# A change to a kernel

A Trainium2 kernel in Tile. Each change is traced through the code before it is run; then its result is given, and at the end why.

## The inputs

From the reference program:

~~~python
D_MODEL = 1024
BATCH = 1
SEQ = 256
DEPTH = 2
N_A = (DEPTH + 1) // 2
N_B = DEPTH // 2
HEAD_DIM = 64
A_GROUPS = 3
A_HEADS_PER_GROUP = 5
A_HEADS = A_GROUPS * A_HEADS_PER_GROUP
A_WIDTH = A_HEADS * HEAD_DIM
DILATED_PATTERNS = ((128, 1), (512, 4), (2048, 16))
QUERY_BLOCK = 128
ROT_DIM = HEAD_DIM // 4
ROPE_THETA = 500000.0
NEG_INF = -1e30
CHUNK = 128
GMLP_HALF = 2 * D_MODEL
GMLP_GROUPS = 8
N_EXPERT_GROUPS = 4
EXPERTS_PER_GROUP = 4
N_EXPERTS = N_EXPERT_GROUPS * EXPERTS_PER_GROUP
TOP_K_INNER = 2
D_EXPERT = 256
EPS = 1e-6
kernel_name = "hybrid_dilated_attn_gmlp_hmoe_encoder"
_drawn_inputs = setup_inputs
def setup_inputs(seed: int = 0) -> dict:
    key = jax.random.key(seed)
    ks = jax.random.split(key, 24)
    f32 = jnp.float32
    def nrm(k, shape, fan_in, s=1.0):
        return jax.random.normal(k, shape, f32) * (s * fan_in ** -0.5)
    def gain(k, shape):
        return 1.0 + 0.02 * jax.random.normal(k, shape, f32)
    D = D_MODEL
    return {
        "x": jax.random.normal(ks[0], (BATCH, SEQ, D), f32),
        "c": jax.random.normal(ks[1], (BATCH, D), f32),
        "norm_mix": gain(ks[2], (DEPTH, D)),
        "norm_ffn": gain(ks[3], (DEPTH, D)),
        "w_ada": nrm(ks[4], (DEPTH, D, 6 * D), D, 0.5),
        "b_ada": 0.01 * jax.random.normal(ks[5], (DEPTH, 6 * D), f32),
        "a_w_qkv": nrm(ks[6], (N_A, D, 3 * A_WIDTH), D),
        "a_w_o": nrm(ks[7], (N_A, A_WIDTH, D), A_WIDTH),
        "b_w_in": nrm(ks[8], (N_B, D, 2 * GMLP_HALF), D),
        "b_v_gain": gain(ks[9], (N_B, GMLP_HALF)),
        "b_w_s": nrm(ks[10], (N_B, GMLP_GROUPS, CHUNK, CHUNK), CHUNK),
        "b_b_s": 1.0 + 0.01 * jax.random.normal(ks[11], (N_B, GMLP_GROUPS, CHUNK), f32),
        "b_w_o": nrm(ks[12], (N_B, GMLP_HALF, D), GMLP_HALF),
        "r_w_group": nrm(ks[13], (DEPTH, D, N_EXPERT_GROUPS), D),
        "r_b_group": 0.01 * jax.random.normal(ks[14], (DEPTH, N_EXPERT_GROUPS), f32),
        "r_w_expert": nrm(ks[15], (DEPTH, N_EXPERT_GROUPS, D, EXPERTS_PER_GROUP), D),
        "r_b_expert": 0.01 * jax.random.normal(ks[16], (DEPTH, N_EXPERT_GROUPS, EXPERTS_PER_GROUP), f32),
        "e_w_gate": nrm(ks[17], (DEPTH, N_EXPERTS, D, D_EXPERT), D),
        "e_w_up": nrm(ks[18], (DEPTH, N_EXPERTS, D, D_EXPERT), D),
        "e_w_down": nrm(ks[19], (DEPTH, N_EXPERTS, D_EXPERT, D), D_EXPERT),
        "final_norm": gain(ks[20], (D,)),
    }
def setup_inputs(seed=0):
    import zlib
    import numpy as np
    out = dict(_drawn_inputs(seed))
    spreads = {}
    factors = {'norm_mix': 4.728,
     'norm_ffn': 3.771,
     'b_ada': 2.864,
     'b_v_gain': 8.0,
     'b_b_s': 8.0,
     'r_b_group': 5.013,
     'r_b_expert': 8.0,
     'final_norm': 2.951}
    for name, (base, spread) in spreads.items():
        noise = np.random.default_rng([zlib.crc32(name.encode()), seed]).standard_normal(out[name].shape)
        drawn = base * np.exp(spread * noise) if base else spread * noise
        out[name] = __import__('jax').numpy.asarray(drawn.astype(out[name].dtype))
    for name, factor in factors.items():
        out[name] = (out[name] * factor).astype(out[name].dtype)
    return out
~~~

## The kernel

This version passes the check below. Parts that the changes do not touch are left out, as marked.

~~~python
from contextlib import ExitStack
import concourse.bass as bass
import concourse.tile as tile
from concourse import mybir
from concourse._compat import with_exitstack
F32 = mybir.dt.float32
F32R = mybir.dt.float32r
BF16 = mybir.dt.bfloat16
I32 = mybir.dt.int32
U32 = mybir.dt.uint32
AF = mybir.ActivationFunctionType
OP = mybir.AluOpType
AX = mybir.AxisListType
PSUM = bass.MemoryType.PSUM
P = 128
D = 1024
T = 256
DC = D // P
NB = T // P
NH = 15
HD = 64
NE = 16
CAP = 64
# ... lines 24 to 29 stand in the diff
def encoder(ctx: ExitStack, tc: tile.TileContext, a: dict, out: bass.AP, dbg=None):
# ... lines 31 to 42 stand in the diff
        return t
    def bank(name, shape=(P, 512)):
        return ps.tile(list(shape), F32, name=name, tag="b", bufs=4)
    def bank2(name, shape=(P, 1024)):
        return ps.tile(list(shape), F32, name=name, tag="s", bufs=2)
    mm = nc.tensor.matmul
    V, S, G = nc.vector, nc.scalar, nc.gpsimd
    def rows(src, n):
        return bass.AP(tensor=src.tensor, offset=src.offset, ap=[[0, P], [1, n]])
    X = [const.tile([P, D], F32, name=f"X{b}") for b in range(NB)]
    cact = const.tile([P, D], F32, name="cact")
    for b in range(NB):
        nc.sync.dma_start(X[b], a["x"][b * P:(b + 1) * P, :])
    nc.scalar.dma_start(cact, rows(a["c"], D))
    cst = const.tile([P, C_N], F32, name="cst")
    nc.scalar.dma_start(cst, a["cst"])
    cols = const.tile([P, K_N], F32, name="cols")
    nc.scalar.dma_start(cols, a["cols"])
    wr = const.tile([P, 2, DC, 32], F32, name="wr")
# ... lines 62 to 64 left out
    ident = cst[:, C_ID:C_ID + P]
    iota = cst[:, C_IOTA:C_IOTA + CAP]
    iota4 = cst[:, C_I4:C_I4 + 4]
    junk = const.tile([P, D], BF16, name="junk")
    nhalf = const.tile([P, 1], F32, name="nhalf")
# ... lines 70 to 74 left out
    zeros = const.tile([P, 512], BF16, name="zeros")
# ... lines 76 to 95 left out
    def gains(l, f, j0, j1):
# ... lines 97 to 102 left out
        for j in [slice(j0, j1)]:
# ... lines 104 to 106 left out
            V.tensor_tensor(b[:, j], modc[l][:, o(sh)], cols[:, o(kb + sh)], op=OP.add)
    def row_gate(l, f):
        c0 = 40 if f else 16
        col = sm.tile([P, DC], F32, name="gcol")
        V.tensor_tensor(col, modc[l][:, c0:c0 + 8], cols[:, K_B + 48 * l + c0:K_B + 48 * l + c0 + 8], op=OP.add)
        g = const.tile([P, D], F32, name=f"gt{l}{f}", tag="gt", bufs=2)
        for h in range(2):
            p = bank("pgt", (P, 4, P))
            for j in range(4):
                nc.tensor.transpose(p[:, j, :], col[:, 4 * h + j:4 * h + j + 1].to_broadcast([P, P]), ident)
            S.activation(g[:, h * 512:(h + 1) * 512], p.rearrange("p a b -> p (a b)"), AF.Copy)
        gt[l, f] = g
    def ada(n):
        for _ in range(n):
            if ada_next[0] >= 48:
                return
            l, i = divmod(ada_next[0], 24)
            ada_next[0] += 1
            w = load("wada", a["w_ada"][l, i])
            for h, c in enumerate(ada_cols(l, i)):
                V.scalar_tensor_tensor(junk, w[:, h * D:(h + 1) * D], 1.0, cact, op0=OP.mult, op1=OP.mult,
# ... lines 128 to 147 stand in the diff
            p = bank("ptr", (P, 4, P))
# ... lines 149 to 250 stand in the diff
            for g in range(3):
                i = 3 * h + g
# ... lines 253 to 269 stand in the diff
                PT[h] = big("PT", (P, 6, T))
            e = prob.pop(s)
            for u in range(2):
                p = bank("pP", (P, 3, P))
# ... lines 274 to 284 stand in the diff
                c = i // 2
                if i % 2 == 0:
                    pav[c] = bank("pav", (P, T))
                r = slice((i % 2) * HD, (i % 2) * HD + HD)
                for kb in range(NB):
                    mm(pav[c][r, :], VV[:, kb, i * HD:(i + 1) * HD], PT[h][:, 2 * POS[g] + kb, :],
# ... lines 291 to 433 stand in the diff
        xlo = big("xlo", (P, NB, D), F32R)
        hT = big("hT", (P, DC, T))
        for b in range(NB):
            r = rstd_of(X[b], b)
            V.tensor_scalar_mul(xnf[:, b, :], X[b], r)
            def evac(b, h, p):
                for j in range(4):
                    k = 4 * h + j
                    o = hT[:, k, b * P:(b + 1) * P]
                    if j % 2:
                        S.activation(o, p[:, j, :], AF.Identity, bias=bb[:, k:k + 1], scale=g[:, k:k + 1])
                    else:
                        V.tensor_scalar(o, p[:, j, :], g[:, k:k + 1], bb[:, k:k + 1], op0=OP.mult, op1=OP.add)
            transpose_rows(xnf[:, b, :], b, evac)
        for b in range(NB):
            S.activation(xhi[:, b, :], xnf[:, b, :], AF.Copy)
            G.tensor_tensor(xlo[:, b, :], xnf[:, b, :], xhi[:, b, :].bitcast(F32), op=OP.subtract)
        pl = bank("pl", (P, T))
        for k in range(DC):
# ... lines 453 to 459 stand in the diff
            nc.tensor.transpose(pt[:, b, :], lt[:, b * P:(b + 1) * P], ident)
        L = sm.tile([P, NB, 32], F32, name="L", bufs=1)
        V.tensor_reduce(L, pt.rearrange("p b (t c) -> p b c t", t=4), axis=AX.X, op=OP.add)
        rbl = rb[:, None, 20 * l:20 * l + 20].to_broadcast([P, NB, 20])
        V.tensor_tensor(LG[:, :, 0:4], L[:, :, 0:4], rbl[:, :, 0:4], op=OP.add)
        V.tensor_tensor(L[:, :, 4:20], L[:, :, 4:20], rbl[:, :, 4:20], op=OP.add)
        m8 = sm.tile([P, 2, NB, 8], F32, name="m8", bufs=1)
        i8 = sm.tile([P, 2, NB, 8], U32, name="i8", bufs=1)
        for b in range(NB):
            V.max(m8[:, 0, b, :], LG[:, b, :])
        for b in range(NB):
            V.max_index(i8[:, 0, b, :], m8[:, 0, b, :], LG[:, b, :])
        fi = sm.tile([P, 3, NB], F32, name="fi", bufs=1)
        V.tensor_copy(fi[:, 0, :], i8[:, 0, :, 0])
        ohg = sm.tile([P, NB, 4], F32, name="ohg", bufs=1)
        i4 = iota4[:, None, :].to_broadcast([P, NB, 4])
        V.tensor_tensor(ohg, i4, fi[:, 0, :, None].to_broadcast([P, NB, 4]), op=OP.is_equal)
        tmp = sm.tile([P, NB, 4, 4], F32, name="tmp", bufs=1)
        for b in range(NB):
            V.tensor_tensor(tmp[:, b], L[:, b, 4:20].rearrange("p (g e) -> p e g", e=4),
                            ohg[:, b, None, :].to_broadcast([P, 4, 4]), op=OP.mult)
# ... lines 481 to 501 left out
        V.tensor_tensor(rk, pr, af, op=OP.mult)
# ... lines 503 to 540 left out
        V.scalar_tensor_tensor(nx, mc[:, 0, :], 3 * CAP + 0.5, mc[:, 1, :], op0=OP.is_gt, op1=OP.add)
        self_ = sel.rearrange("p b e c -> p b (e c)")
        sgf = sg.rearrange("p b e c -> p b (e c)")
        xeT, wts, pgu = {}, {}, {}
        def gather(q, part=None):
            if not part:
                xeT[q] = big("xeT", (P, DC, T))
            for h in range(4) if part is None else (2 * part, 2 * part + 1):
                p = bank("pg", (P, 2, T))
                for u in range(2):
                    d = 2 * h + u
                    for b in range(NB):
                        for xi, x_ in enumerate((xhi, xlo)):
                            mm(p[:, u, :], x_[:, b, d * P:(d + 1) * P], self_[:, b, q * T:(q + 1) * T],
                               start=(b == 0 and xi == 0), stop=(b == 1 and xi == 1), skip_group_check=True)
                for u in range(2):
                    d = 2 * h + u
                    if u:
                        S.activation(xeT[q][:, d, :], p[:, u, :], AF.Identity, bias=bb[:, d:d + 1],
                                     scale=g[:, d:d + 1])
# ... lines 561 to 574 stand in the diff
                    mm(o[e * CAP:(e + 1) * CAP, :], x[:, k, c0 + e * CAP:c0 + (e + 1) * CAP],
                       wts[p][e, k // 4][:, (k % 4) * 512:(k % 4 + 1) * 512], start=(k == 0), stop=(k == 7),
                       skip_group_check=True)
        def slots(src):
            t = bank("pst", (P, T))
            for b in range(NB):
# ... lines 581 to 591 stand in the diff
        def turn(s):
# ... lines 593 to 603 stand in the diff
                    for e in range(2):
                        mm(t[e * CAP:(e + 1) * CAP, :], at[:, f, e * CAP:(e + 1) * CAP],
                           wts[p][e][:, f, n * 512:(n + 1) * 512], start=(f == 0), stop=(f == 1),
                           skip_group_check=True)
                sl = slice(n * 512, (n + 1) * 512)
                S.activation(hi[:, sl], t, AF.Copy)
                V.tensor_tensor(lo[:, sl], t, hi[:, sl].bitcast(F32), op=OP.subtract)
            return hi, lo
        y = [bank2("y") for b in range(NB)]
        def scatter(st, Y, first, last):
            for b in range(NB):
                for xi in range(2):
                    for n in range(2):
                        mm(y[b][:, n * 512:(n + 1) * 512], st[:, b * P:(b + 1) * P],
                           Y[xi][:, n * 512:(n + 1) * 512], start=(first and xi == 0),
                           stop=(last and xi == 1), skip_group_check=True)
        def extra(p):
            v = nc.values_load(nx[0:1, p:p + 1], min_val=0, max_val=3)
            with tc.If(v > 0):
                rx = sm.tile([P, NB, 2], F32, name="rx", bufs=1)
# ... lines 624 to 631 stand in the diff
                        V.tensor_tensor(gx[:, b], sx[:, b].bitcast(F32),
# ... lines 633 to 639 stand in the diff
                            for xi, x_ in enumerate((xhi, xlo)):
                                mm(t, x_[:, b, d * P:(d + 1) * P], sxf[:, b, :], start=(b == 0 and xi == 0),
                                   stop=(b == 1 and xi == 1))
                        V.tensor_scalar(xe[:, d, :], t, g[:, d:d + 1], bb[:, d:d + 1], op0=OP.mult, op1=OP.add)
                    gs_, st = slots(lambda b: gxf[:, b, :])
                    o = bank("pgux")
                    gate_up(p, o, xe, 0, 0, 8)
                    scatter(st, down(p, turn(activate(o, gs_))), False, False)
        gather(0)
        nxt = slots(lambda b: sgf[:, b, 0:P])
        for b in range(NB):
            for n in range(2):
# ... lines 652 to 660 stand in the diff
                nxt = slots(lambda b: sgf[:, b, (p + 1) * P:(p + 2) * P])
            if p < 6:
                gather(p // 2 + 1, p % 2)
            at = turn(act)
# ... lines 665 to 683 stand in the diff
    for b in range(NB):
        r = rstd_of(X[b], b)
        o = big("o", (P, D))
        V.scalar_tensor_tensor(o, X[b], r, fn, op0=OP.mult, op1=OP.mult)
        nc.sync.dma_start(out[b * P:(b + 1) * P, :], o)
def _layout(np, i):
    f = lambda n: np.asarray(i[n])
    ada = f("w_ada").transpose(0, 2, 1).reshape(2, 6, DC, P, D)
    tiles = []
    for s in (0, 3):
        tiles.append(np.stack([ada[:, s], ada[:, s + 1]], axis=3))
        tiles.append(ada[:, s + 2].reshape(2, 4, 2, P, D).transpose(0, 1, 3, 2, 4))
    w_ada = np.concatenate(tiles, axis=1).reshape(2, 24, P, 2 * D)
    perm = [g * 5 + h for h in range(5) for g in range(3)]
    qkv = f("a_w_qkv")[0].reshape(D, 3, NH, HD)[:, :, perm, :].reshape(DC, P, 3, NH * HD)
    w_qk = qkv[:, :, 0:2].reshape(DC, P, 2 * NH * HD)
    w_v = qkv[:, :, 2].reshape(4, 2, P, NH * HD).transpose(0, 2, 1, 3)
    w_o = f("a_w_o")[0].reshape(NH, HD, D)[perm].reshape(NH * HD, D)
    w_in = f("b_w_in")[0].reshape(2, 4, P, 2, 4, 512)
    w_in = w_in[:, :, :, ::-1].transpose(3, 4, 0, 2, 1, 5).reshape(16, P, 2048)
    w_s = f("b_w_s")[0].transpose(2, 0, 1)
    b_wo = f("b_w_o")[0].reshape(8, 2, P, D).transpose(0, 2, 1, 3)
    gu = np.stack([f("e_w_gate"), f("e_w_up")], axis=3).reshape(2, NE, 2, 4, P, 512)
    e_gu = gu.transpose(0, 1, 2, 4, 3, 5).reshape(2, NE, 2, P, 2048)
    e_dn = f("e_w_down").reshape(2, NE, 2, P, D).transpose(0, 1, 3, 2, 4).reshape(2, NE, P, 2048)
# ... lines 709 to 716 left out
    cst = np.zeros((P, C_N), np.float32)
# ... lines 718 to 729 left out
    mask = np.where(ok, np.float32(0), np.float32(NEG)).reshape(NB, P, 768).transpose(1, 0, 2)
    r = dict(x=f("x")[0], c=f("c"), w_ada=w_ada, w_qk=w_qk, w_v=w_v, w_o=w_o, w_in=w_in, w_s=w_s,
             b_s=f("b_b_s").reshape(1, D), b_wo=b_wo, e_gu=e_gu, e_dn=e_dn, w_r=w_r, rb=rb, cols=cols, cst=cst,
             mask=mask, final_norm=f("final_norm").reshape(1, D))
# ... lines 734 to 746 left out
~~~

## The check

Each version is built for the chip and then run in the instruction-level simulator with its race detector on. The run must end, and the outputs must be finite and agree with the reference within bounds. A version can fail by a data race, a semaphore race, a deadlock, NaN or inf, wrong values, a read of memory that it has not written, or a refusal by the build. The simulator fills memory that was never written with NaN and refuses most reads of bytes that still belong to an earlier tile. Tile gives a tile its slot at its first write; tiles of one tag take their slots in the order in which the code first writes them, while other ready work may be reordered; a deadlock over slots is found when the kernel is built.

## Change 1, to the kernel above

~~~diff
--- before.py
+++ after.py
@@ -24,6 +24,7 @@
 NEG = -1e30
 EPS = 1e-6
 POS = (0, 2, 1)
+W8, W4, K1 = 17, 6, 10
 C_ID, C_TRI, C_IOTA, C_I4, C_COS, C_SIN, C_N = 0, 128, 256, 320, 324, 340, 356
 K_B, K_NORM, K_VG, K_N = 0, 96, 128, 144
 @with_exitstack
@@ -31,12 +32,21 @@
     nc = tc.nc
     ctx.enter_context(tc.manual_schedule())
     const = ctx.enter_context(tc.tile_pool(name="const", bufs=1))
-    w8 = ctx.enter_context(tc.tile_pool(name="w8", bufs=16))
-    w4 = ctx.enter_context(tc.tile_pool(name="w4", bufs=2))
+    w8 = ctx.enter_context(tc.tile_pool(name="w8", bufs=W8))
+    w4 = ctx.enter_context(tc.tile_pool(name="w4", bufs=W4))
+    k1 = ctx.enter_context(tc.tile_pool(name="k1", bufs=K1))
     sm = ctx.enter_context(tc.tile_pool(name="sm", bufs=3))
     ps = ctx.enter_context(tc.tile_pool(name="ps", bufs=1, space=PSUM))
     def big(name, shape=(P, 2048), dt=F32):
         return w8.tile(list(shape), dt, name=name, tag="w8")
+    def mid(name, shape=(P, D), dt=F32):
+        return w4.tile(list(shape), dt, name=name, tag="w4")
+    def small(name, shape=(P, T), dt=F32):
+        return k1.tile(list(shape), dt, name=name, tag="k1")
+    def warm(n):
+        p = bank("warm")
+        for _ in range(n):
+            mm(p, zeros[:, 0:P], zeros, start=True, stop=True)
     def load(name, src, shape=(P, 2048)):
         t = big(name, shape)
         nc.sync.dma_start(t, src)
@@ -128,20 +138,16 @@
                                        accum_out=modc[l][:, c:c + 1])
             if i == 7 and l > 0:
                 gains(l, 0, 0, 8)
-            elif i == 11:
-                row_gate(l, 0)
             elif i == 19:
                 gains(l, 1, 0, 8)
-            elif i == 23:
-                row_gate(l, 1)
     def ada_to(n):
         ada(n - ada_next[0])
-    def rstd_of(src, b, square=True):
-        ss = sm.tile([P, 1], F32, name="ss")
-        S.activation(junk, src, AF.Square, accum_out=ss)
+    def rstd_of(src, b):
+        ss = sm.tile([P, 2], F32, name="ss")
+        S.activation(junk, src, AF.Square, scale=1.0 / 32.0, accum_out=ss[:, 0:1])
+        V.tensor_scalar_add(ss[:, 1:2], ss[:, 0:1], EPS)
         r = sm.tile([P, 1], F32, name="rstd")
-        G.tensor_scalar(r, ss, 1.0 / D, EPS, op0=OP.mult, op1=OP.add)
-        G.tensor_tensor(r, r, nhalf, op=OP.pow)
+        G.tensor_tensor(r, ss[:, 1:2], nhalf, op=OP.pow)
         return r
     def transpose_rows(xn, b, evac):
         for h in range(2):
@@ -149,102 +155,107 @@
             for j in range(4):
                 nc.tensor.transpose(p[:, j, :], xn[:, (4 * h + j) * P:(4 * h + j + 1) * P], ident)
             evac(b, h, p)
-    def split(w, n):
-        hi = w4.tile([P, D], F32R, name="whi")
-        lo = w4.tile([P, D], F32R, name="wlo")
-        S.activation(hi[:, :n], w, AF.Copy)
-        V.tensor_tensor(lo[:, :n], w, hi[:, :n].bitcast(F32), op=OP.subtract)
+    def split(w, n, eng, m=P):
+        hi, lo = mid("whi", dt=F32R), mid("wlo", dt=F32R)
+        S.activation(hi[:m, :n], w, AF.Copy)
+        eng.tensor_tensor(lo[:m, :n], w, hi[:m, :n].bitcast(F32), op=OP.subtract)
         return hi, lo
     def residual(y, g, b):
+        t = mid("rt")
         for n in range(2):
             sl = slice(n * 512, (n + 1) * 512)
-            t = sm.tile([P, 512], F32, name="rt", bufs=2)
-            V.tensor_tensor(t, y[:, sl], g[:, sl], op=OP.mult)
-            V.tensor_tensor(X[b][:, sl], X[b][:, sl], t, op=OP.add)
+            V.tensor_tensor(t[:, sl], y[:, sl], g[:, sl], op=OP.mult)
+            (V if n else G).tensor_tensor(X[b][:, sl], X[b][:, sl], t[:, sl], op=OP.add)
+    def three(x, w):
+        return ((x[0], w[0]), (x[0], w[1]), (x[1], w[0]))
     def attention():
         xnT = big("xnT", (P, DC, T))
         for b in range(NB):
             r = rstd_of(X[b], b)
-            xn = big("xn", (P, D))
+            xn = mid("xn")
             V.tensor_scalar_mul(xn, X[b], r)
             def evac(b, h, p):
                 S.activation(xnT[:, 4 * h:4 * h + 4, b * P:(b + 1) * P], p, AF.Copy)
             transpose_rows(xn, b, evac)
-        hhi = big("hhi", (P, DC, T), F32R)
-        hlo = big("hlo", (P, DC, T), F32R)
+        hx = (big("hhi", (P, DC, T), F32R), big("hlo", (P, DC, T), F32R))
         pq = {(b, n): bank("pq") for b in range(NB) for n in range(2)}
         pk = [bank2("pk") for b in range(NB)]
         def acc(b, n):
             return pq[b, n][:, :480] if n < 2 else pk[b][:, (n - 2) * 512:(n - 2) * 512 + 480]
+        def project(o, j, w):
+            for b in range(NB):
+                for i, (x_, w_) in enumerate(three(hx, w)):
+                    for n in range(2):
+                        mm(o(b, n), x_[:, j, b * P:(b + 1) * P], w_[:, n * 480:(n + 1) * 480],
+                           start=(j == 0 and i == 0), stop=(j == 7 and i == 2))
         for j in range(DC):
             ada(1)
             gains(0, 0, j, j + 1)
             g, bb = GS[0, 0]
-            h = sm.tile([P, T], F32, name="hj", bufs=2)
+            h = small("hj")
             V.tensor_scalar(h, xnT[:, j, :], g[:, j:j + 1], bb[:, j:j + 1], op0=OP.mult, op1=OP.add)
-            S.activation(hhi[:, j, :], h, AF.Copy)
-            V.tensor_tensor(hlo[:, j, :], h, hhi[:, j, :].bitcast(F32), op=OP.subtract)
+            S.activation(hx[0][:, j, :], h, AF.Copy)
+            V.tensor_tensor(hx[1][:, j, :], h, hx[0][:, j, :].bitcast(F32), op=OP.subtract)
             w = load("wqk", a["w_qk"][j], (P, 1920))
             for u in range(2):
-                hi, lo = split(w[:, u * 960:(u + 1) * 960], 960)
-                for b in range(NB):
-                    for xi, (x_, ws) in enumerate(((hhi, (hi, lo)), (hlo, (hi,)))):
-                        for wi, w_ in enumerate(ws):
-                            for n in range(2):
-                                mm(acc(b, 2 * u + n), x_[:, j, b * P:(b + 1) * P], w_[:, n * 480:(n + 1) * 480],
-                                   start=(j == 0 and xi == 0 and wi == 0), stop=(j == 7 and xi == 1))
+                ws = split(w[:, u * 960:(u + 1) * 960], 960, V if u else G)
+                project(lambda b, n: acc(b, 2 * u + n), j, ws)
+        wv = {0: load("wv", a["w_v"][0], (P, 2, 960))}
+        vs = {0: split(wv[0][:, 0, :], 960, G)}
         QK = [big("QK", (P, 30, HD)) for b in range(NB)]
-        for b in range(NB):
-            qf = QK[b].rearrange("p h d -> p (h d)")
-            for n in range(4):
-                if n % 2:
-                    V.tensor_copy(qf[:, n * 480:(n + 1) * 480], acc(b, n))
-                else:
-                    S.activation(qf[:, n * 480:(n + 1) * 480], acc(b, n), AF.Copy)
+        for u in range(2):
+            for b in range(NB):
+                qf = QK[b].rearrange("p h d -> p (h d)")
+                for n in (2 * u, 2 * u + 1):
+                    if n % 2:
+                        V.tensor_copy(qf[:, n * 480:(n + 1) * 480], acc(b, n))
+                    else:
+                        S.activation(qf[:, n * 480:(n + 1) * 480], acc(b, n), AF.Copy)
         pv = {(b, n): bank("pv") for b in range(NB) for n in range(2)}
         VV = big("VV", (P, NB, 960))
-        wv = None
+        QT = [big("QT", (P, 8, T)) for _ in range(2)]
+        def rope(b):
+            r1, r2 = QK[b][:, :, 0:8], QK[b][:, :, 8:16]
+            cos = cst[:, None, C_COS + 8 * b:C_COS + 8 * b + 8].to_broadcast([P, 30, 8])
+            sin = cst[:, None, C_SIN + 8 * b:C_SIN + 8 * b + 8].to_broadcast([P, 30, 8])
+            t = mid("rope", (P, 4, 30, 8))
+            V.tensor_tensor(t[:, 0], r1, cos, op=OP.mult)
+            V.tensor_tensor(t[:, 1], r2, sin, op=OP.mult)
+            V.tensor_tensor(t[:, 2], r2, cos, op=OP.mult)
+            V.tensor_tensor(t[:, 3], r1, sin, op=OP.mult)
+            V.tensor_tensor(r1, t[:, 0], t[:, 1], op=OP.subtract)
+            V.tensor_tensor(r2, t[:, 2], t[:, 3], op=OP.add)
+        def turn_qk(b, u):
+            p = bank2("pT", (P, 8, P))
+            for c in range(8):
+                w = P if c < 7 else HD
+                src = QK[b].rearrange("p h d -> p (h d)")[:, u * 960 + c * P:u * 960 + c * P + w]
+                nc.tensor.transpose(p[:w, c, :], src, ident)
+            sl = slice(b * P, (b + 1) * P)
+            S.activation(QT[u][:, 0:7, sl], p[:, 0:7, :], AF.Copy)
+            V.tensor_copy(QT[u][:HD, 7, sl], p[:HD, 7, :])
         for j in range(DC):
-            if j % 2 == 0:
-                wv = load("wv", a["w_v"][j // 2], (P, 2, 960))
-            hi, lo = split(wv[:, j % 2, :], 960)
-            for b in range(NB):
-                for xi, (x_, ws) in enumerate(((hhi, (hi, lo)), (hlo, (hi,)))):
-                    for wi, w_ in enumerate(ws):
-                        for n in range(2):
-                            mm(pv[b, n][:, :480], x_[:, j, b * P:(b + 1) * P], w_[:, n * 480:(n + 1) * 480],
-                               start=(j == 0 and xi == 0 and wi == 0), stop=(j == 7 and xi == 1))
-            if j in (1, 2):
-                b = j - 1
-                r1, r2 = QK[b][:, :, 0:8], QK[b][:, :, 8:16]
-                cos = cst[:, None, C_COS + 8 * b:C_COS + 8 * b + 8].to_broadcast([P, 30, 8])
-                sin = cst[:, None, C_SIN + 8 * b:C_SIN + 8 * b + 8].to_broadcast([P, 30, 8])
-                t = sm.tile([P, 4, 30, 8], F32, name="rope", bufs=1)
-                V.tensor_tensor(t[:, 0], r1, cos, op=OP.mult)
-                V.tensor_tensor(t[:, 1], r2, sin, op=OP.mult)
-                V.tensor_tensor(t[:, 2], r2, cos, op=OP.mult)
-                V.tensor_tensor(t[:, 3], r1, sin, op=OP.mult)
-                V.tensor_tensor(r1, t[:, 0], t[:, 1], op=OP.subtract)
-                V.tensor_tensor(r2, t[:, 2], t[:, 3], op=OP.add)
+            if j + 1 < DC:
+                if (j + 1) % 2 == 0:
+                    wv[j + 1] = load("wv", a["w_v"][(j + 1) // 2], (P, 2, 960))
+                vs[j + 1] = split(wv[(j + 1) // 2 * 2][:, (j + 1) % 2, :], 960, G)
+            project(lambda b, n: pv[b, n][:, :480], j, vs.pop(j))
+            if j < 2:
+                rope(j)
+            elif 3 <= j < 7:
+                turn_qk((j - 3) % 2, (j - 3) // 2)
+            if j % 2:
+                ada(1)
         mask = load("mask", a["mask"], (P, NB, 768))
-        QT = [big("QT", (P, 8, T)) for _ in range(2)]
-        for b in range(NB):
-            for u in range(2):
-                p = bank2("pT", (P, 8, P))
-                for c in range(8):
-                    w = P if c < 7 else HD
-                    src = QK[b].rearrange("p h d -> p (h d)")[:, u * 960 + c * P:u * 960 + c * P + w]
-                    nc.tensor.transpose(p[:w, c, :], src, ident)
-                sl = slice(b * P, (b + 1) * P)
-                S.activation(QT[u][:, 0:7, sl], p[:, 0:7, :], AF.Copy)
-                V.tensor_copy(QT[u][:HD, 7, sl], p[:HD, 7, :])
         for b in range(NB):
             for n in range(2):
-                S.activation(VV[:, b, n * 480:(n + 1) * 480], pv[b, n][:, :480], AF.Copy)
-        ohi = big("ohi", (P, 8, T), F32R)
-        olo = big("olo", (P, 8, T), F32R)
-        pav = {}
-        PT, prob = {}, {}
+                o = VV[:, b, n * 480:(n + 1) * 480]
+                if n:
+                    V.tensor_copy(o, pv[b, n][:, :480])
+                else:
+                    S.activation(o, pv[b, n][:, :480], AF.Copy)
+        ox = (big("ohi", (P, 8, T), F32R), big("olo", (P, 8, T), F32R))
+        pav, PT, prob, tot = {}, {}, {}, {}
         def score(s):
             h, qb = divmod(s, 2)
             p = bank2("pS")
@@ -253,17 +264,18 @@
                 r = slice((i % 2) * HD, (i % 2) * HD + HD)
                 mm(p[:, POS[g] * T:(POS[g] + 1) * T], QT[0][r, i // 2, qb * P:(qb + 1) * P], QT[1][r, i // 2, :],
                    start=True, stop=True)
-            e = big("prob", (P, 768))
-            V.tensor_tensor(e, p[:, :768], mask[:, qb, :], op=OP.add)
-            mx = sm.tile([P, 1], F32, name="mx")
-            V.tensor_reduce(mx, e, axis=AX.X, op=OP.max)
-            V.tensor_scalar_mul(mx, mx, -0.125)
-            tot = sm.tile([P, 1], F32, name="tot")
-            S.activation(e, e, AF.Exp, bias=mx, scale=0.125, accum_out=tot)
+            return p
+        def soften(s, p):
+            e = mid("prob", (P, 768))
+            mn = sm.tile([P, 1], F32, name="mn")
+            V.tensor_tensor_reduce(e, p[:, :768], mask[:, s % 2, :], -0.125, -NEG, OP.add, OP.min, mn)
+            tot[s] = sm.tile([P, 1], F32, name="tot")
+            S.activation(e, e, AF.Exp, bias=mn, scale=-1.0, accum_out=tot[s])
+            prob[s] = e
+        def normalise(s):
             ri = sm.tile([P, 1], F32, name="ri")
-            V.reciprocal(ri, tot)
-            G.tensor_scalar(e, e, ri, None, op0=OP.mult)
-            prob[s] = e
+            V.reciprocal(ri, tot.pop(s))
+            V.tensor_scalar_mul(prob[s], prob[s], ri)
         def turn(s):
             h, qb = divmod(s, 2)
             if qb == 0:
@@ -274,11 +286,7 @@
                 for c in range(3):
                     k = (3 * u + c) * P
                     nc.tensor.transpose(p[:, c, :], e[:, k:k + P], ident)
-                o = PT[h][:, 3 * u:3 * u + 3, qb * P:(qb + 1) * P]
-                if u:
-                    V.tensor_copy(o, p)
-                else:
-                    S.activation(o, p, AF.Copy)
+                S.activation(PT[h][:, 3 * u:3 * u + 3, qb * P:(qb + 1) * P], p, AF.Copy)
         def values(h):
             for g in range(3):
                 i = 3 * h + g
@@ -291,143 +299,170 @@
                        start=(kb == 0), stop=(kb == NB - 1), skip_group_check=True)
                 if i % 2 == 1 or i == NH - 1:
                     w = P if i % 2 else HD
-                    S.activation(ohi[:w, c, :], pav[c][:w, :], AF.Copy)
-                    V.tensor_tensor(olo[:w, c, :], pav[c][:w, :], ohi[:w, c, :].bitcast(F32), op=OP.subtract)
-        score(0)
-        for s in range(10):
-            if s + 1 < 10:
-                score(s + 1)
-            turn(s)
-            if s % 2:
-                values(s // 2)
+                    S.activation(ox[0][:w, c, :], pav[c][:w, :], AF.Copy)
+                    V.tensor_tensor(ox[1][:w, c, :], pav[c][:w, :], ox[0][:w, c, :].bitcast(F32), op=OP.subtract)
+        wo = {}
+        def load_wo(i):
+            if i < 3:
+                wo[i] = load("wo", a["w_o"][2 * i * P:(2 * i + 2) * P, :].rearrange("(k p) d -> p k d", p=P), (P, 2, D))
+            else:
+                wo[i] = big("wo", (P, 2, D))
+                nc.sync.dma_start(wo[i][:, 0, :], a["w_o"][6 * P:7 * P, :])
+                nc.sync.dma_start(wo[i][:HD, 1, :], a["w_o"][7 * P:7 * P + HD, :])
+        def split_wo(c):
+            m = P if c < 7 else HD
+            return split(wo[c // 2][:m, c % 2, :], D, G, m)
+        for s in range(13):
+            if s < 10:
+                p = score(s)
+            if 2 <= s < 12:
+                turn(s - 2)
+            if 1 <= s < 11:
+                normalise(s - 1)
+            if s < 10:
+                soften(s, p)
+            if s >= 4 and s % 2 == 0:
+                values((s - 4) // 2)
+            if s in (6, 10):
+                load_wo(s // 4 - 1)
+        row_gate(0, 0)
+        y = [bank2("y") for b in range(NB)]
+        ws = {0: split_wo(0)}
+        for c in range(8):
+            m = P if c < 7 else HD
+            if c + 1 < 8:
+                if c + 1 in (4, 6):
+                    load_wo((c + 1) // 2)
+                ws[c + 1] = split_wo(c + 1)
+            if c < 7:
+                for b in range(NB):
+                    proj_out(y, b, ox, ws[c], c, m, c == 0, False)
             ada(1)
-        y = [bank2("y") for b in range(NB)]
-        wo = None
-        for c in range(8):
-            w = P if c < 7 else HD
-            if c == 7:
-                wo = load("wo", a["w_o"][c * P:c * P + w, :], (w, D))
-                wc = wo
-            else:
-                if c % 2 == 0:
-                    wo = load("wo", a["w_o"][c * P:(c + 1 + (c < 6)) * P, :].rearrange("(k p) d -> p k d", p=P),
-                              (P, 2 if c < 6 else 1, D))
-                wc = wo[:, c % 2, :]
-            hi = w4.tile([P, D], F32R, name="whi")
-            lo = w4.tile([P, D], F32R, name="wlo")
-            S.activation(hi[:w], wc, AF.Copy)
-            V.tensor_tensor(lo[:w], wc, hi[:w].bitcast(F32), op=OP.subtract)
-            for b in range(NB):
-                for xi, (x_, ws) in enumerate(((ohi, (hi, lo)), (olo, (hi,)))):
-                    for wi, w_ in enumerate(ws):
-                        for n in range(2):
-                            mm(y[b][:, n * 512:(n + 1) * 512], x_[:w, c, b * P:(b + 1) * P],
-                               w_[:w, n * 512:(n + 1) * 512],
-                               start=(c == 0 and xi == 0 and wi == 0), stop=(c == 7 and xi == 1))
-        ada_to(12)
-        for b in range(NB):
+        for b in range(NB):
+            proj_out(y, b, ox, ws[7], 7, HD, False, True)
             residual(y[b], gt[0, 0], b)
+    def proj_out(y, b, x, w, c, m, first, last):
+        for i, (x_, w_) in enumerate(three(x, w)):
+            for n in range(2):
+                mm(y[b][:, n * 512:(n + 1) * 512], x_[:m, c, b * P:(b + 1) * P], w_[:m, n * 512:(n + 1) * 512],
+                   start=(first and i == 0), stop=(last and i == 2))
     def gating():
         g, bb = GS[1, 0]
-        hhi = big("hhi", (P, DC, T), F32R)
-        hlo = big("hlo", (P, DC, T), F32R)
+        hx = (big("hhi", (P, DC, T), F32R), big("hlo", (P, DC, T), F32R))
         for b in range(NB):
             r = rstd_of(X[b], b)
-            xn = big("xn", (P, D))
+            xn = mid("xn")
             V.tensor_scalar_mul(xn, X[b], r)
             def evac(b, h, p):
+                t = mid("hk", (P, 4, P))
                 for j in range(4):
                     k = 4 * h + j
-                    t = sm.tile([P, P], F32, name="hk")
-                    V.tensor_scalar(t, p[:, j, :], g[:, k:k + 1], bb[:, k:k + 1], op0=OP.mult, op1=OP.add)
-                    o = hhi[:, k, b * P:(b + 1) * P]
-                    S.activation(o, t, AF.Copy)
-                    V.tensor_tensor(hlo[:, k, b * P:(b + 1) * P], t, o.bitcast(F32), op=OP.subtract)
+                    if j % 2:
+                        S.activation(t[:, j, :], p[:, j, :], AF.Identity, bias=bb[:, k:k + 1], scale=g[:, k:k + 1])
+                    else:
+                        V.tensor_scalar(t[:, j, :], p[:, j, :], g[:, k:k + 1], bb[:, k:k + 1],
+                                        op0=OP.mult, op1=OP.add)
+                o = hx[0][:, 4 * h:4 * h + 4, b * P:(b + 1) * P]
+                S.activation(o, t, AF.Copy)
+                V.tensor_tensor(hx[1][:, 4 * h:4 * h + 4, b * P:(b + 1) * P], t, o.bitcast(F32), op=OP.subtract)
             transpose_rows(xn, b, evac)
+        win, ws = {}, {}
+        def fetch(i):
+            if i < 32:
+                t = i // 2
+                if i % 2 == 0:
+                    win[t] = load("win", a["w_in"][t])
+                ws[i] = split(win[t][:, (i % 2) * D:(i % 2 + 1) * D], D, G if i % 2 else V)
+                if i % 2:
+                    del win[t]
         vv = [big("vv") for b in range(NB)]
+        st = [sm.tile([P, 4, 6], F32, name="bst") for b in range(NB)]
+        fetch(0)
         for n in range(4):
             pv = [bank("pvv") for b in range(NB)]
-            for kk in range(2):
-                w = load("win", a["w_in"][2 * n + kk])
-                for k2 in range(2):
-                    hi, lo = split(w[:, k2 * D:(k2 + 1) * D], D)
-                    for k in range(2):
-                        kc = 4 * kk + 2 * k2 + k
-                        for b in range(NB):
-                            for xi, (x_, ws) in enumerate(((hhi, (hi, lo)), (hlo, (hi,)))):
-                                for wi, w_ in enumerate(ws):
-                                    mm(pv[b], x_[:, kc, b * P:(b + 1) * P], w_[:, k * 512:(k + 1) * 512],
-                                       start=(kc == 0 and xi == 0 and wi == 0), stop=(kc == 7 and xi == 1))
-                ada(1)
+            for q in range(4):
+                i = 4 * n + q
+                fetch(i + 1)
+                w = ws.pop(i)
+                for k in range(2):
+                    kc = 2 * q + k
+                    for b in range(NB):
+                        for u, (x_, w_) in enumerate(three(hx, w)):
+                            mm(pv[b], x_[:, kc, b * P:(b + 1) * P], w_[:, k * 512:(k + 1) * 512],
+                               start=(kc == 0 and u == 0), stop=(kc == 7 and u == 2))
             for b in range(NB):
                 S.activation(vv[b][:, n * 512:(n + 1) * 512], pv[b], AF.Gelu)
+                V.bn_stats(st[b][:, n, :], vv[b][:, n * 512:(n + 1) * 512])
+            ada(1)
+        for b in range(NB):
+            mv = sm.tile([P, 2], F32, name="bmv")
+            V.bn_aggr(mv, st[b].rearrange("p a b -> p (a b)"))
+            r = sm.tile([P, 2], F32, name="lrs")
+            V.tensor_scalar_add(r[:, 0:1], mv[:, 1:2], EPS)
+            G.tensor_tensor(r[:, 1:2], r[:, 0:1], nhalf, op=OP.pow)
+            V.tensor_scalar(vv[b], vv[b], mv[:, 0:1], r[:, 1:2], op0=OP.subtract, op1=OP.mult)
         wsb = load("wsb", a["w_s"], (P, 8, P))
-        bsb = load("bsb", rows(a["b_s"], D), (P, 8, P))
-        uT = [big("uT", (P, 8, T)) for _ in range(2)]
-        for n in range(4):
-            pu = [bank("pu", (P, 2, T)) for _ in range(2)]
-            for kk in range(2):
-                w = load("win", a["w_in"][8 + 2 * n + kk])
-                for k2 in range(2):
-                    hi, lo = split(w[:, k2 * D:(k2 + 1) * D], D)
-                    for k in range(2):
-                        kc = 4 * kk + 2 * k2 + k
-                        for f in range(4):
-                            for wi, (w_, xs) in enumerate(((hi, (hhi, hlo)), (lo, (hhi,)))):
-                                for xi, x_ in enumerate(xs):
-                                    mm(pu[f // 2][:, f % 2, :], w_[:, k * 512 + f * P:k * 512 + (f + 1) * P],
-                                       x_[:, kc, :], start=(kc == 0 and wi == 0 and xi == 0 and f % 2 == 0),
-                                       stop=(kc == 7 and wi == 1), skip_group_check=True)
-                ada(1)
-            for u in range(2):
-                c = 4 * n + 2 * u
-                S.activation(uT[c // 8][:, c % 8:c % 8 + 2, :], pu[u], AF.Gelu)
-            if n == 0:
-                for b in range(NB):
-                    st = sm.tile([P, 4, 6], F32, name="bst")
-                    for q in range(4):
-                        V.bn_stats(st[:, q, :], vv[b][:, q * 512:(q + 1) * 512])
-                    mv = sm.tile([P, 2], F32, name="bmv")
-                    V.bn_aggr(mv, st.rearrange("p a b -> p (a b)"))
-                    r = sm.tile([P, 1], F32, name="lrs")
-                    G.tensor_scalar(r, mv[:, 1:2], EPS, None, op0=OP.add)
-                    G.tensor_tensor(r, r, nhalf, op=OP.pow)
-                    V.tensor_scalar(vv[b], vv[b], mv[:, 0:1], r, op0=OP.subtract, op1=OP.mult)
-        y = [bank2("y") for b in range(NB)]
+        bsb = mid("bsb", (P, 8, P))
+        nc.sync.dma_start(bsb, rows(a["b_s"], D))
+        gx = ([big("ghi", (P, 8, T), F32R) for _ in range(2)], [big("glo", (P, 8, T), F32R) for _ in range(2)])
+        uT = {}
         def gate_chunk(c):
             p = bank("pvs", (P, T))
             for b in range(NB):
                 mm(p[:, b * P:(b + 1) * P], vv[b][:, c * P:(c + 1) * P], wsb[:, c // 2, :], start=True, stop=True)
-            t = sm.tile([P, NB, P], F32, name="gch")
+            t = small("gch", (P, NB, P))
             V.scalar_tensor_tensor(t, p.rearrange("p (b q) -> p b q", b=NB), cols[:, K_VG + c:K_VG + c + 1],
                                    bsb[:, c // 2:c // 2 + 1, :].to_broadcast([P, NB, P]), op0=OP.mult, op1=OP.add)
             tf = t.rearrange("p b q -> p (b q)")
-            V.tensor_tensor(tf, tf, uT[c // 8][:, c % 8, :], op=OP.mult)
-            ghi = sm.tile([P, T], F32R, name="ghi")
-            glo = sm.tile([P, T], F32R, name="glo")
-            S.activation(ghi, tf, AF.Copy)
-            V.tensor_tensor(glo, tf, ghi.bitcast(F32), op=OP.subtract)
-            return ghi, glo
-        nxt = gate_chunk(0)
-        w = None
+            V.tensor_tensor(tf, tf, uT[c // 4][:, c % 4, :], op=OP.mult)
+            hi = gx[0][c // 8][:, c % 8, :]
+            S.activation(hi, tf, AF.Copy)
+            V.tensor_tensor(gx[1][c // 8][:, c % 8, :], tf, hi.bitcast(F32), op=OP.subtract)
+        for n in range(4):
+            pu = [bank("pu", (P, 2, T)) for _ in range(2)]
+            for q in range(4):
+                i = 16 + 4 * n + q
+                fetch(i + 1)
+                w = ws.pop(i)
+                for k in range(2):
+                    kc = 2 * q + k
+                    for f in range(4):
+                        for u, (x_, w_) in enumerate(three(hx, w)):
+                            mm(pu[f // 2][:, f % 2, :], w_[:, k * 512 + f * P:k * 512 + (f + 1) * P], x_[:, kc, :],
+                               start=(kc == 0 and u == 0 and f % 2 == 0), stop=(kc == 7 and u == 2),
+                               skip_group_check=True)
+                if n > 0:
+                    gate_chunk(4 * (n - 1) + q)
+            uT[n] = mid("uT", (P, 4, T))
+            for u in range(2):
+                S.activation(uT[n][:, 2 * u:2 * u + 2, :], pu[u], AF.Gelu)
+            ada(1)
+        y = [bank2("y") for b in range(NB)]
+        wo, ws = {}, {}
+        def fetch_o(c):
+            if c < 16:
+                if c % 2 == 0:
+                    wo[c // 2] = load("bwo", a["b_wo"][c // 2], (P, 2, D))
+                ws[c] = split(wo[c // 2][:, c % 2, :], D, G if c % 2 else V)
+        fetch_o(0)
         for c in range(16):
-            ghi, glo = nxt
-            if c % 2 == 0:
-                w = load("bwo", a["b_wo"][c // 2], (P, 2, D))
-            hi, lo = split(w[:, c % 2, :], D)
-            if c + 1 < 16:
-                nxt = gate_chunk(c + 1)
-            for b in range(NB):
-                for xi, (x_, ws) in enumerate(((ghi, (hi, lo)), (glo, (hi,)))):
-                    for wi, w_ in enumerate(ws):
-                        for n in range(2):
-                            mm(y[b][:, n * 512:(n + 1) * 512], x_[:, b * P:(b + 1) * P],
-                               w_[:, n * 512:(n + 1) * 512],
-                               start=(c == 0 and xi == 0 and wi == 0), stop=(c == 15 and xi == 1))
-        ada_to(36)
-        for b in range(NB):
+            fetch_o(c + 1)
+            if c == 0:
+                gate_chunk(12)
+            if 2 <= c < 5:
+                gate_chunk(11 + c)
+            xg = (gx[0][c // 8], gx[1][c // 8])
+            for b in range(NB):
+                if c < 15:
+                    proj_out(y, b, xg, ws[c], c % 8, P, c == 0, False)
+            if c in (6, 8, 10, 12):
+                ada(1)
+            if c == 13:
+                row_gate(1, 0)
+        for b in range(NB):
+            proj_out(y, b, xg, ws[15], 7, P, False, True)
             residual(y[b], gt[1, 0], b)
-    def experts(l):
+    def experts(l, fill):
         g, bb = GS[l, 1]
         xnf = big("xnf", (P, NB, D))
         xhi = big("xhi", (P, NB, D), F32R)
@@ -453,7 +488,7 @@
             q = k % 4
             mm(pl[q * 32:(q + 1) * 32, :], wr[:, l, k, :], hT[:, k, :], start=(k < 4), stop=(k >= 4),
                skip_group_check=True)
-        lt = sm.tile([P, T], F32, name="lt", bufs=1)
+        lt = small("lt")
         S.activation(lt, pl, AF.Copy)
         pt = bank("plt", (P, NB, P))
         for b in range(NB):
@@ -561,14 +596,15 @@
                     else:
                         V.tensor_scalar(xeT[q][:, d, :], p[:, u, :], g[:, d:d + 1], bb[:, d:d + 1],
                                         op0=OP.mult, op1=OP.add)
-        def weights(p):
-            wts[p] = {}
-            pgu[p] = bank("pgu")
-            for k2 in range(2):
+        def weights(p, part):
+            if part == 0:
+                wts[p] = {}
+                for k2 in range(2):
+                    for e in range(2):
+                        wts[p][e, k2] = load("wgu", a["e_gu"][l, 2 * p + e, k2])
+            else:
                 for e in range(2):
-                    wts[p][e, k2] = load("wgu", a["e_gu"][l, 2 * p + e, k2])
-            for e in range(2):
-                wts[p][e] = load("wdn", a["e_dn"][l, 2 * p + e], (P, 2, D))
+                    wts[p][e] = load("wdn", a["e_dn"][l, 2 * p + e], (P, 2, D))
         def gate_up(p, o, x, c0, k0, k1):
             for k in range(k0, k1):
                 for e in range(2):
@@ -581,11 +617,11 @@
                 nc.tensor.transpose(t[:, b * P:(b + 1) * P], src(b), ident)
             gs_ = sm.tile([P, 1], F32, name="gs", bufs=4)
             S.activation(junk[:, :T], t, AF.Copy, accum_out=gs_)
-            st = sm.tile([P, T], F32R, name="ST", bufs=4)
+            st = small("ST", dt=F32R)
             V.tensor_scalar(st, t, 0.0, None, op0=OP.is_gt)
             return gs_, st
         def activate(o, gs_):
-            s = sm.tile([P, T], F32, name="silu", bufs=2)
+            s = small("silu")
             S.activation(s, o[:, 0:T], AF.Silu)
             V.scalar_tensor_tensor(s, o[:, T:2 * T], gs_, s, op0=OP.mult, op1=OP.mult)
             return s
@@ -593,11 +629,11 @@
             t = bank("pat", (P, 2, P))
             for f in range(2):
                 nc.tensor.transpose(t[:, f, :], s[:, f * P:(f + 1) * P], ident)
-            o = sm.tile([P, 2, P], F32, name="atT", bufs=2)
+            o = small("atT", (P, 2, P))
             V.tensor_copy(o, t)
             return o
         def down(p, at):
-            hi, lo = w4.tile([P, D], F32R, name="whi"), w4.tile([P, D], F32R, name="wlo")
+            hi, lo = mid("yhi", dt=F32R), mid("ylo", dt=F32R)
             for n in range(2):
                 t = bank("pd")
                 for f in range(2):
@@ -624,8 +660,8 @@
                 V.tensor_copy(rx, rk[:, :, 2 * p:2 * p + 2])
                 with tc.For_i(0, v, 1):
                     V.tensor_scalar_add(rx, rx, -float(CAP))
-                    sx = sm.tile([P, NB, 2, CAP], F32R, name="sx", bufs=1)
-                    gx = sm.tile([P, NB, 2, CAP], F32, name="gx", bufs=1)
+                    sx = small("sx", (P, NB, 2, CAP), F32R)
+                    gx = small("gx", (P, NB, 2, CAP))
                     for b in range(NB):
                         V.tensor_tensor(sx[:, b], iota[:, None, :].to_broadcast([P, 2, CAP]),
                                         rx[:, b, :, None].to_broadcast([P, 2, CAP]), op=OP.is_equal)
@@ -633,7 +669,7 @@
                                         gf[:, b, 2 * p:2 * p + 2, None].to_broadcast([P, 2, CAP]), op=OP.mult)
                     sxf = sx.rearrange("p b e c -> p b (e c)")
                     gxf = gx.rearrange("p b e c -> p b (e c)")
-                    xe = big("xe", (P, DC, P))
+                    xe = mid("xe", (P, DC, P))
                     for d in range(DC):
                         t = bank("pgx", (P, P))
                         for b in range(NB):
@@ -652,9 +688,11 @@
                 mm(y[b][:, n * 512:(n + 1) * 512], zeros[:, 0:P], zeros, start=True, stop=False,
                    skip_group_check=True)
         prev = None
+        weights(0, 0)
         for p in range(8):
             gs_, st = nxt
-            weights(p)
+            weights(p, 1)
+            pgu[p] = bank("pgu")
             gate_up(p, pgu[p], xeT[p // 2], (p % 2) * P, 0, 8)
             act = activate(pgu[p], gs_)
             if p + 1 < 8:
@@ -665,19 +703,22 @@
             if prev:
                 scatter(*prev, False, False)
             prev = (st, down(p, at))
+            if p < 7:
+                weights(p + 1, 0)
             extra(p)
+            ada(fill[p])
+            if p == 5:
+                row_gate(l, 1)
         scatter(*prev, False, True)
         for b in range(NB):
             residual(y[b], gt[l, 1], b)
     attention()
     if dbg: dbg("X_attn", X)
-    ada_to(32)
-    experts(0)
+    experts(0, (2, 2, 2, 2, 1, 1, 1, 1))
     if dbg: dbg("X_moe0", X)
     gating()
     if dbg: dbg("X_gate", X)
-    ada_to(48)
-    experts(1)
+    experts(1, (1, 1, 1, 1, 0, 0, 0, 0))
     if dbg: dbg("X_moe1", X)
     fn = const.tile([P, D], F32, name="fn", tag="gt", bufs=2)
     nc.scalar.dma_start(fn, rows(a["final_norm"], D))
~~~

### Trace

1. Hunks in order.
 - Constants W8, W4, K1 = 17, 6, 10. Tag w8 gets 17 slots, `w4` becomes one tag of 6 × 4 KiB, and the new `k1` is 10 × 1 KiB; `warm` is defined.
 - `ada` loses its two `row_gate` calls.
 - `rstd_of` folds 1/D into Square and uses V for the epsilon.
 - `split` takes an engine and `m`; `residual` uses a mid tile and G; `three` is new.
 - Attention: prefetched `wv` splits, rope and transposes inside the V loop, a new softmax, a pipelined score loop, `load_wo`, `proj_out`.
 - Gating: prefetch `fetch`/`fetch_o`, bn_stats per column block, `gx` in four big tiles, `uT` in mids.
 - Experts: `weights` in two parts, several sm tiles moved to k1 and xe to w4, `ada(fill[p])`, `row_gate(l, 1)` at p == 5.
 - The `ada_to` calls at the end go.

2. Space. w8 grows from 128 to 136 KiB. w4 held names whi and wlo, two 4 KiB buffers each, 16 KiB; it is now 24. k1 adds 10. That adds 26 KiB. From sm go hj 2, rope 3.75, rt 4, hk 1.5, gch 3, ghi 3, glo 3, lt 1, ST 4, silu 2, atT 2, sx 1, gx 1: about 31 KiB. The footprint shrinks. PSUM stays at 4 + 2·2 = 8 banks.

3. Do the gates and gains exist before they are read? The counter runs as follows. Attention's first loop: 0 to 8. V loop, `if j % 2`: to 12, so i = 8..11 have filled columns 16..23 before `row_gate(0, 0)`. The out-projection's eight `ada(1)`: to 20, and i == 19 calls `gains(0, 1, 0, 8)` before `experts(0)` reads GS[0,1]. Fill (2,2,2,2,1,1,1,1): to 24 after p = 1, so `row_gate(0, 1)` at p = 5 has its columns; to 32 at p = 7, where l = 1, i = 7 runs `gains(1, 0, 0, 8)`. Gating: 36 after the v loop, 40 after the u loop, 44 after c = 12, so i = 19 has run and `row_gate(1, 0)` at c = 13 has i = 8..11. `experts(1)` reaches 48 at p = 3. Every reader has its writer.

4. gt has 2 slots: (0,0), (0,1), (1,0), (1,1), fn. Each takes the slot of the tile two back, whose `residual` was emitted earlier.

5. `rstd_of`: scale 1/32 inside a square gives 1/1024 = 1/D. `ss[:, 0:1]` is written by S, `ss[:, 1:2]` by V, and read by G from SBUF. `residual` puts G on `X[b]` and `t`, both SBUF; the PSUM read `y[:, sl]` stays on V. The Trainium skill's PSUM page bars GpSimd from PSUM, and `split`'s G operands are SBUF also.

6. Attention projection. pq takes all 4 b banks and pk both s tiles. `project` starts at j == 0, i == 0 for each n; each n has its own bank, so no start clears another sum. The evacuation of u = 0 releases pq before pv's first matmul. Mids at u: two pairs, 4. In the V loop at j = 0: vs[0], vs[1] and rope, 5; vs[2] comes after project(0). `wv` keys: j+1 = 1 gives key 0, j+1 = 2 gives key 2, loaded just above, and j+1 = 7 gives key 6. `turn_qk` at j = 3, 4, 5, 6 covers (0,0),(1,0),(0,1),(1,1), after rope at j = 0, 1 and after pk is evacuated.

7. Softmax: `V.tensor_tensor_reduce(e, p[:, :768], mask..., -0.125, -NEG, OP.add, OP.min, mn)`. Read as (in0+in1)·scale with a min seeded at 1e30, e = −s/8 and mn = −max(s/8). `AF.Exp, bias=mn, scale=-1.0` gives exp(s/8 − max). Masked entries are about 1.25e29, below the seed, and go to 0. The argument order is not shown; the name-less arguments fit that reading. Only in0 is PSUM. This stays a mild uncertainty, since the Trainium skill does not say.

8. Score pipeline. s = 0: score, soften. s = 2: score(2), turn(0), normalise(1), soften(2); prob[0] was normalised at s = 1. s = 4: turn(2), values(0) after turns 0 and 1. s = 12: values(4) after turn(9) at s = 11. prob live: two when soften runs. tot has 3 buffers with at most two live. b banks: one pav may cross between h, with two pP and a new pav; it fits 4. PT: two live.

9. Out-projection. wo[0], wo[1] load at s = 6, 10; wo[2], wo[3] at c + 1 = 4, 6. wo[3] chunk 1 is written only on 64 partitions; is the rest read? `m = P if c < 7 else HD` limits split, and `proj_out(y, b, ox, ws[7], 7, HD, ...)` limits the matmul. ox chunk 7 is likewise written and read to 64. Mids: ws[c], ws[c+1], 4.

10. Gating slots, the tightest place. In the u loop at n = 1..3, when `fetch(i + 1)` writes: bsb 1, uT[n-1] 1, ws[i] 2, the new pair 2: exactly 6. ws[i-1] was last read by matmuls emitted before. When uT[n] is written, chunks 4(n-1)..4(n-1)+3 have read uT[n-1] and only one pair lives. After n = 3: bsb, uT[3], ws[0] and ws[1], again 6; chunks 12..15 run at c = 0, 2, 3, 4, and each pair goes before the pair two on. No first write waits on a later instruction.
 Big tiles: hx 2, vv 2, wsb 1, gx 4, win or bwo 2, wada 1, 12 of 17.

11. Gating indices: i = 4n + q gives t = 2n + q//2, half q%2, kc = 2q + k, as the layout wants; 16 + i reaches t = 8..15. pu starts only on f even at kc 0, and f odd finds cleared bits and overwrites. Pvs uses its own bank: 2 + 1 of 4. gx chunks 0..11 exist before c = 0; chunk 12 comes at c = 0, 15 at c = 4. bst holds two tiles of 3 buffers.

12. Experts. `weights(0, 0)` makes wts[0]; `weights(p, 1)` adds wdn before `down`. At `extra(p)`: xhi, xlo, two xeT, 6 of wts[p], 4 prefetched: 14, and xe has moved to w4. Sel and sg are created in left-out lines; if big, and assuming xeT counted at two, that is 16, with wada arriving only after wts[p] can go. It fits 17 on printed lines. Mids: prev pair 2, xe 1, inner pair 2, 5. k1: st p and p+1, sx, gx, ST, silu, atT, 7 of 10.

13. Weighing. No certain fault appears. The riskiest new access is the six-slot w4 use in the u loop, closed by `uT[n] = mid(...)` coming after the last `gate_chunk(4 * (n - 1) + q)`. Left over are the reduce's signature and the unseen big tiles in experts. Forecast: it passes.

Verdict before the run: it passes the check (chance of passing: 77 in 100).

### Result

The version passed the check.

## Why change 1 passed

A near version deadlocked:

~~~text
DeadlockException: Deadlock detected!
Tile wada_1530 (needed by I-1531, InstDMACopy from kernel.py::52) is waiting for a slot of tag 'w8' of pool 'w8' (bufs=18); all of that tag's slots are held by sel_1338, sg_1359, wdn_1443, wdn_1445, wdn_1526, wdn_1528, wgu_1435, wgu_1437, wgu_1439, wgu_1441, wgu_1518, wgu_1520, wgu_1522, wgu_1524, xeT_1379, xeT_1474, xhi_1232, xlo_1233.
If the tiles on a line above must be live at the same time, raise bufs= for their tag or give some of them another tag.
  line 781, in kernel: with tile.TileContext(nc) as tc:
~~~

From that version to this one:

~~~diff
--- before.py
+++ after.py
@@ -25,5 +25,5 @@
 EPS = 1e-6
 POS = (0, 2, 1)
-W8, W4, K1 = 18, 4, 10
+W8, W4, K1 = 17, 6, 10
 C_ID, C_TRI, C_IOTA, C_I4, C_COS, C_SIN, C_N = 0, 128, 256, 320, 324, 340, 356
 K_B, K_NORM, K_VG, K_N = 0, 96, 128, 144
@@ -597,11 +597,13 @@
                         V.tensor_scalar(xeT[q][:, d, :], p[:, u, :], g[:, d:d + 1], bb[:, d:d + 1],
                                         op0=OP.mult, op1=OP.add)
-        def weights(p):
-            wts[p] = {}
-            for k2 in range(2):
+        def weights(p, part):
+            if part == 0:
+                wts[p] = {}
+                for k2 in range(2):
+                    for e in range(2):
+                        wts[p][e, k2] = load("wgu", a["e_gu"][l, 2 * p + e, k2])
+            else:
                 for e in range(2):
-                    wts[p][e, k2] = load("wgu", a["e_gu"][l, 2 * p + e, k2])
-            for e in range(2):
-                wts[p][e] = load("wdn", a["e_dn"][l, 2 * p + e], (P, 2, D))
+                    wts[p][e] = load("wdn", a["e_dn"][l, 2 * p + e], (P, 2, D))
         def gate_up(p, o, x, c0, k0, k1):
             for k in range(k0, k1):
@@ -687,7 +689,8 @@
                    skip_group_check=True)
         prev = None
-        weights(0)
+        weights(0, 0)
         for p in range(8):
             gs_, st = nxt
+            weights(p, 1)
             pgu[p] = bank("pgu")
             gate_up(p, pgu[p], xeT[p // 2], (p % 2) * P, 0, 8)
@@ -702,7 +705,7 @@
             prev = (st, down(p, at))
             if p < 7:
-                weights(p + 1)
+                weights(p + 1, 0)
+            extra(p)
             ada(fill[p])
-            extra(p)
             if p == 5:
                 row_gate(l, 1)
~~~

The tight place is tag w8 in the expert loop. `extra(p)` still reads `wts[p]` through `gate_up` and `down`, so six tiles stay held until it ends. The near version called `weights(p + 1)`, taking six more, and then `ada(fill[p])` before `extra(p)`. Its message lists all 18 holders: sel, sg, xhi, xlo, two xeT, eight wgu and four wdn. wada_1530 needed a nineteenth slot. Likely it waited for the older six, whose last reader came later in the code. The message names the holders, not that reader.

This version closes it twice. `weights(p + 1, 0)` takes only four wgu, so the peak is 4 + 2 + 6 + 4 = 16 of 17. `extra(p)` now precedes `ada(fill[p])`, so `wts[p]` is released first and the wada load finds about ten held. `weights(p, 1)` takes the two wdn on the next trip. Loading all six early with `W8` at 17 would need 18; that is not run. The rule, first write takes the slot in code order, comes from the stated check. The build gave no program for the near version.

`W4` also rose from 4 to 6. The gating count comes to six, but the near version's message does not reach it.

On a chip. No chip run of this version is shown, and a pass in the simulator leaves that open.

The trace in hindsight. Step 12 decided it: 16 of 17 in w8, with wada arriving after `wts[p]` can go. It did not quote the order that secures this, `extra(p)` before `ada(fill[p])`. Step 13 instead put the greatest risk in "the six-slot w4 use in the u loop"; the near version's run shows only that w8 can run out too, since its build stopped there with `W4` at 4.



Step 12 assumed sel and sg were big and xeT counted two; the message confirms all four in w8. Step 7 guessed the argument order of `tensor_tensor_reduce`; the matching values support that reading.

To carry over. When weight prefetch is added to a loop over a slot-limited tag, count the tiles held at each new load, including those whose last reader is a conditional block later in the trip, and check that this block is emitted before the next load that needs their slots.
